# Filler matmuls on the tensor engine in the prompt-attention unit loop

A Trainium2 kernel in raw Bass, reviewed for correctness before it was run.

## The reference

~~~python
import jax, jax.numpy as jnp
from jax import lax
import numpy as np
D_MODEL = 1024
BATCH = 1
SEQ = 512
DEPTH = 2
DEC_BATCH = 8
DEC_SEQ = 1
PAST_LEN = 1024
PAGE_SIZE = 128
N_HEADS = 16
HEAD_DIM = D_MODEL // N_HEADS
N_KV_HEADS = 4
GROUP = N_HEADS // N_KV_HEADS
ROPE_FRACTION = 4
ROPE_THETA = 500000.0
N_IDX_HEADS = 8
IDX_DIM = 64
TOPK_MAX = 256
D_FF = 2816
CONV_W = 3
Q_BLOCK = 128
N_MIXERS = 2
N_A_LAYERS = (DEPTH + 1) // 2
N_B_LAYERS = DEPTH // 2
EPS = 1e-6
FORGET_BIAS_MEAN = 4.0
QKV_COLS = (N_HEADS + 2 * N_KV_HEADS) * HEAD_DIM
IN_A_COLS = QKV_COLS + N_IDX_HEADS * IDX_DIM + IDX_DIM + N_IDX_HEADS
IN_B_COLS = QKV_COLS + N_HEADS
A_SPLITS = (N_HEADS * HEAD_DIM, (N_HEADS + N_KV_HEADS) * HEAD_DIM, QKV_COLS,
            QKV_COLS + N_IDX_HEADS * IDX_DIM, QKV_COLS + N_IDX_HEADS * IDX_DIM + IDX_DIM)
B_SPLITS = (N_HEADS * HEAD_DIM, (N_HEADS + N_KV_HEADS) * HEAD_DIM, QKV_COLS)
kernel_name = 'hybrid_dsa_fox_convffn_adaln_step'
def rmsnorm(x, g):
    xf = x.astype(jnp.float32)
    y = xf * lax.rsqrt(jnp.mean(xf * xf, axis=-1, keepdims=True) + EPS)
    return (y * g.astype(jnp.float32)).astype(x.dtype)
def adaln(c, w, b):
    m = jax.nn.silu(c) @ w + b
    return jnp.split(m[:, None, :], 6, axis=-1)
def modulate(h, shift, scale):
    return h * (1 + scale) + shift
def rope_partial(x, pos):
    rd = x.shape[-1] // ROPE_FRACTION
    half = rd // 2
    inv_freq = ROPE_THETA ** (-jnp.arange(half, dtype=jnp.float32) / half)
    ang = pos.astype(jnp.float32)[:, None] * inv_freq[None, :]
    cos = jnp.cos(ang)[:, None, :]
    sin = jnp.sin(ang)[:, None, :]
    xf = x.astype(jnp.float32)
    x1, x2 = xf[..., :half], xf[..., half:rd]
    rot = jnp.concatenate([x1 * cos - x2 * sin, x1 * sin + x2 * cos], axis=-1).astype(x.dtype)
    return jnp.concatenate([rot, x[..., rd:]], axis=-1)
def paged_past(cache, layer, page_table):
    g = cache[layer, page_table]
    return g.reshape((g.shape[0], g.shape[1] * g.shape[2]) + g.shape[3:])
def dsa_project(h, w_in, pos):
    B, T, _ = h.shape
    q, k, v, iq, ik, iw = jnp.split(h @ w_in, A_SPLITS, axis=-1)
    q = rope_partial(q.reshape(B, T, N_HEADS, HEAD_DIM), pos)
    k = rope_partial(k.reshape(B, T, N_KV_HEADS, HEAD_DIM), pos)
    v = v.reshape(B, T, N_KV_HEADS, HEAD_DIM)
    iq = rope_partial(iq.reshape(B, T, N_IDX_HEADS, IDX_DIM), pos)
    ik = rope_partial(ik.reshape(B, T, 1, IDX_DIM), pos)[:, :, 0]
    return q, k, v, iq, ik, iw
def dsa_attend(q, iq, iw, qpos, k, v, ik, kpos, n_sel):
    B, Tq = q.shape[:2]
    f32 = jnp.float32
    dots = jnp.einsum('bqhd,bsd->bqhs', iq.astype(f32), ik.astype(f32))
    score = jnp.einsum('bqhs,bqh->bqs', jax.nn.relu(dots), iw.astype(f32))
    causal = kpos[None, :] <= qpos[:, None]
    score = jnp.where(causal[None], score, -jnp.inf)
    top_score, idx = lax.top_k(score, n_sel)
    valid = jnp.isfinite(top_score)
    ks = jax.vmap(lambda a, i: a[i])(k, idx)
    vs = jax.vmap(lambda a, i: a[i])(v, idx)
    qg = q.reshape(B, Tq, N_KV_HEADS, GROUP, HEAD_DIM).astype(f32)
    logits = jnp.einsum('bqkgd,bqnkd->bqkgn', qg, ks.astype(f32)) * (HEAD_DIM ** -0.5)
    logits = jnp.where(valid[:, :, None, None, :], logits, -jnp.inf)
    p = jax.nn.softmax(logits, axis=-1)
    o = jnp.einsum('bqkgn,bqnkd->bqkgd', p.astype(vs.dtype), vs)
    return o.reshape(B, Tq, N_HEADS * HEAD_DIM)
def dsa_prompt(h, w_in, w_o):
    B, T, _ = h.shape
    pos = jnp.arange(T)
    q, k, v, iq, ik, iw = dsa_project(h, w_in, pos)
    n_sel = min(TOPK_MAX, T // 4)
    def block(start):
        sl = lambda a: lax.dynamic_slice_in_dim(a, start, Q_BLOCK, axis=1)
        qpos = start + jnp.arange(Q_BLOCK)
        return dsa_attend(sl(q), sl(iq), sl(iw), qpos, k, v, ik, pos, n_sel)
    o = lax.map(block, jnp.arange(0, T, Q_BLOCK))
    o = jnp.swapaxes(o, 0, 1).reshape(B, T, N_HEADS * HEAD_DIM)
    return o @ w_o, k, v, ik
def dsa_sample(h, w_in, w_o, k_past, v_past, ik_past):
    B, T, _ = h.shape
    qpos = PAST_LEN + jnp.arange(T)
    q, k, v, iq, ik, iw = dsa_project(h, w_in, qpos)
    k_all = jnp.concatenate([k_past.astype(k.dtype), k], axis=1)
    v_all = jnp.concatenate([v_past.astype(v.dtype), v], axis=1)
    ik_all = jnp.concatenate([ik_past.astype(ik.dtype), ik], axis=1)
    L = k_all.shape[1]
    n_sel = min(TOPK_MAX, L // 4)
    o = dsa_attend(q, iq, iw, qpos, k_all, v_all, ik_all, jnp.arange(L), n_sel)
    return o @ w_o, k, v, ik
def fox_project(h, w_in, b_f):
    B, T, _ = h.shape
    q, k, v, fg = jnp.split(h @ w_in, B_SPLITS, axis=-1)
    logf = jax.nn.log_sigmoid(fg.astype(jnp.float32) + b_f.astype(jnp.float32))
    return (q.reshape(B, T, N_HEADS, HEAD_DIM), k.reshape(B, T, N_KV_HEADS, HEAD_DIM),
            v.reshape(B, T, N_KV_HEADS, HEAD_DIM), logf)
def fox_attend(q, cq, qpos, k, v, ck, kpos):
    B, Tq = q.shape[:2]
    L = k.shape[1]
    f32 = jnp.float32
    qg = q.reshape(B, Tq, N_KV_HEADS, GROUP, HEAD_DIM).astype(f32)
    logits = jnp.einsum('bqkgd,bskd->bkgqs', qg, k.astype(f32)) * (HEAD_DIM ** -0.5)
    cq_ = cq.reshape(B, Tq, N_KV_HEADS, GROUP).transpose(0, 2, 3, 1)[..., :, None]
    ck_ = ck.reshape(B, L, N_KV_HEADS, GROUP).transpose(0, 2, 3, 1)[..., None, :]
    logits = logits + (cq_ - ck_)
    causal = kpos[None, :] <= qpos[:, None]
    p = jax.nn.softmax(jnp.where(causal, logits, -jnp.inf), axis=-1)
    o = jnp.einsum('bkgqs,bskd->bqkgd', p.astype(v.dtype), v)
    return o.reshape(B, Tq, N_HEADS * HEAD_DIM)
def fox_prompt(h, w_in, b_f, w_o):
    B, T, _ = h.shape
    q, k, v, logf = fox_project(h, w_in, b_f)
    c = jnp.cumsum(logf, axis=1)
    pos = jnp.arange(T)
    def block(start):
        sl = lambda a: lax.dynamic_slice_in_dim(a, start, Q_BLOCK, axis=1)
        qpos = start + jnp.arange(Q_BLOCK)
        return fox_attend(sl(q), sl(c), qpos, k, v, c, pos)
    o = lax.map(block, jnp.arange(0, T, Q_BLOCK))
    o = jnp.swapaxes(o, 0, 1).reshape(B, T, N_HEADS * HEAD_DIM)
    return o @ w_o, k, v, logf
def fox_sample(h, w_in, b_f, w_o, k_past, v_past, logf_past):
    B, T, _ = h.shape
    q, k, v, logf = fox_project(h, w_in, b_f)
    k_all = jnp.concatenate([k_past.astype(k.dtype), k], axis=1)
    v_all = jnp.concatenate([v_past.astype(v.dtype), v], axis=1)
    c = jnp.cumsum(jnp.concatenate([logf_past.astype(jnp.float32), logf], axis=1), axis=1)
    L = k_all.shape[1]
    qpos = PAST_LEN + jnp.arange(T)
    o = fox_attend(q, c[:, L - T:], qpos, k_all, v_all, c, jnp.arange(L))
    return o @ w_o, k, v, logf
def conv_ffn(h, w_up, conv_w, conv_b, w_down, buf):
    T = h.shape[1]
    a, b = jnp.split(h @ w_up, 2, axis=-1)
    ext = jnp.concatenate([buf.astype(a.dtype), a], axis=1)
    conv = conv_b + sum(ext[:, i:i + T] * conv_w[i] for i in range(CONV_W))
    y = (jax.nn.silu(conv) * b) @ w_down
    return y, ext[:, T:]
def setup_inputs(seed: int = 0) -> dict:
    key = jax.random.key(seed)
    k = jax.random.split(key, 32)
    f32 = jnp.float32
    nrm = lambda kk, shape, s: jax.random.normal(kk, shape, f32) * s
    n_pages = PAST_LEN // PAGE_SIZE
    n_used = DEC_BATCH * n_pages
    n_pool = n_used + (n_used + 3) // 4
    page_table = jax.random.permutation(k[0], n_pool)[:n_used].reshape(DEC_BATCH, n_pages).astype(jnp.int32)
    kv_a = (N_A_LAYERS, n_pool, PAGE_SIZE, N_KV_HEADS, HEAD_DIM)
    kv_b = (N_B_LAYERS, n_pool, PAGE_SIZE, N_KV_HEADS, HEAD_DIM)
    d_in = D_MODEL ** -0.5
    return {
        'x_prompt': nrm(k[1], (BATCH, SEQ, D_MODEL), 1.0),
        'x_sample': nrm(k[2], (DEC_BATCH, DEC_SEQ, D_MODEL), 1.0),
        'cache_k_a': nrm(k[3], kv_a, 1.0),
        'cache_v_a': nrm(k[4], kv_a, 1.0),
        'cache_kidx_a': nrm(k[5], (N_A_LAYERS, n_pool, PAGE_SIZE, IDX_DIM), 1.0),
        'cache_k_b': nrm(k[6], kv_b, 1.0),
        'cache_v_b': nrm(k[7], kv_b, 1.0),
        'cache_logf_b': jax.nn.log_sigmoid(FORGET_BIAS_MEAN + nrm(k[8], (N_B_LAYERS, n_pool, PAGE_SIZE, N_HEADS), 0.5)),
        'state_conv': nrm(k[9], (DEPTH, DEC_BATCH, CONV_W - 1, D_FF), 1.0),
        'page_table': page_table,
        'c_prompt': nrm(k[10], (BATCH, D_MODEL), 1.0),
        'c_sample': nrm(k[11], (DEC_BATCH, D_MODEL), 1.0),
        'w_ada': nrm(k[12], (DEPTH, D_MODEL, 6 * D_MODEL), 0.5 * d_in),
        'b_ada': nrm(k[13], (DEPTH, 6 * D_MODEL), 0.02),
        'g_mix': 1.0 + nrm(k[14], (DEPTH, D_MODEL), 0.02),
        'g_ffn': 1.0 + nrm(k[15], (DEPTH, D_MODEL), 0.02),
        'w_in_a': nrm(k[16], (N_A_LAYERS, D_MODEL, IN_A_COLS), d_in),
        'w_o_a': nrm(k[17], (N_A_LAYERS, N_HEADS * HEAD_DIM, D_MODEL), (N_HEADS * HEAD_DIM) ** -0.5),
        'w_in_b': nrm(k[18], (N_B_LAYERS, D_MODEL, IN_B_COLS), d_in),
        'b_f': FORGET_BIAS_MEAN + nrm(k[19], (N_B_LAYERS, N_HEADS), 0.5),
        'w_o_b': nrm(k[20], (N_B_LAYERS, N_HEADS * HEAD_DIM, D_MODEL), (N_HEADS * HEAD_DIM) ** -0.5),
        'w_up': nrm(k[21], (DEPTH, D_MODEL, 2 * D_FF), d_in),
        'conv_w': nrm(k[22], (DEPTH, CONV_W, D_FF), CONV_W ** -0.5),
        'conv_b': nrm(k[23], (DEPTH, D_FF), 0.02),
        'w_down': nrm(k[24], (DEPTH, D_FF, D_MODEL), D_FF ** -0.5),
        'g_final': 1.0 + nrm(k[25], (D_MODEL,), 0.02),
    }
def reference(x_prompt, x_sample, cache_k_a, cache_v_a, cache_kidx_a, cache_k_b, cache_v_b,
              cache_logf_b, state_conv, page_table, c_prompt, c_sample, w_ada, b_ada, g_mix,
              g_ffn, w_in_a, w_o_a, w_in_b, b_f, w_o_b, w_up, conv_w, conv_b, w_down, g_final):
    xp, xs = x_prompt, x_sample
    B = xp.shape[0]
    ka_p, va_p, ia_p, kb_p, vb_p, lb_p, cv_p = [], [], [], [], [], [], []
    ka_s, va_s, ia_s, kb_s, vb_s, lb_s, cv_s = [], [], [], [], [], [], []
    for i in range(DEPTH):
        mp = adaln(c_prompt, w_ada[i], b_ada[i])
        ms = adaln(c_sample, w_ada[i], b_ada[i])
        hp = modulate(rmsnorm(xp, g_mix[i]), mp[0], mp[1])
        hs = modulate(rmsnorm(xs, g_mix[i]), ms[0], ms[1])
        j = i // N_MIXERS
        if i % N_MIXERS == 0:
            op, k1, v1, i1 = dsa_prompt(hp, w_in_a[j], w_o_a[j])
            os_, k2, v2, i2 = dsa_sample(hs, w_in_a[j], w_o_a[j],
                                         paged_past(cache_k_a, j, page_table),
                                         paged_past(cache_v_a, j, page_table),
                                         paged_past(cache_kidx_a, j, page_table))
            ka_p.append(k1); va_p.append(v1); ia_p.append(i1)
            ka_s.append(k2); va_s.append(v2); ia_s.append(i2)
        else:
            op, k1, v1, l1 = fox_prompt(hp, w_in_b[j], b_f[j], w_o_b[j])
            os_, k2, v2, l2 = fox_sample(hs, w_in_b[j], b_f[j], w_o_b[j],
                                         paged_past(cache_k_b, j, page_table),
                                         paged_past(cache_v_b, j, page_table),
                                         paged_past(cache_logf_b, j, page_table))
            kb_p.append(k1); vb_p.append(v1); lb_p.append(l1)
            kb_s.append(k2); vb_s.append(v2); lb_s.append(l2)
        xp = xp + mp[2] * op
        xs = xs + ms[2] * os_
        hp = modulate(rmsnorm(xp, g_ffn[i]), mp[3], mp[4])
        hs = modulate(rmsnorm(xs, g_ffn[i]), ms[3], ms[4])
        fp, bp = conv_ffn(hp, w_up[i], conv_w[i], conv_b[i], w_down[i],
                          jnp.zeros((B, CONV_W - 1, D_FF), hp.dtype))
        fs, bs = conv_ffn(hs, w_up[i], conv_w[i], conv_b[i], w_down[i], state_conv[i])
        xp = xp + mp[5] * fp
        xs = xs + ms[5] * fs
        cv_p.append(bp); cv_s.append(bs)
    y_prompt = rmsnorm(xp, g_final)
    y_sample = rmsnorm(xs, g_final)
    return (y_prompt, y_sample,
            jnp.stack(ka_p), jnp.stack(va_p), jnp.stack(ia_p),
            jnp.stack(kb_p), jnp.stack(vb_p), jnp.stack(lb_p), jnp.stack(cv_p),
            jnp.stack(ka_s), jnp.stack(va_s), jnp.stack(ia_s),
            jnp.stack(kb_s), jnp.stack(vb_s), jnp.stack(lb_s), jnp.stack(cv_s))
_drawn_inputs = setup_inputs
def setup_inputs(seed=0):
    import zlib
    import numpy as np
    out = dict(_drawn_inputs(seed))
    spreads = {}
    factors = {'cache_logf_b': 39.029, 'g_mix': 2.72, 'g_ffn': 2.886, 'conv_b': 8.0, 'g_final': 7.765}
    for name, (base, spread) in spreads.items():
        noise = np.random.default_rng([zlib.crc32(name.encode()), seed]).standard_normal(out[name].shape)
        drawn = base * np.exp(spread * noise) if base else spread * noise
        out[name] = __import__('jax').numpy.asarray(drawn.astype(out[name].dtype))
    for name, factor in factors.items():
        out[name] = (out[name] * factor).astype(out[name].dtype)
    return out
~~~

## The kernel before

This version passed the check below.

Parts that the change does not touch are left out, as marked.

~~~python
from contextlib import ExitStack
import numpy as np
import concourse.bass as bass
from concourse import mybir
F32 = mybir.dt.float32
F32R = mybir.dt.float32r
I32 = mybir.dt.int32
ALU = mybir.AluOpType
ACT = mybir.ActivationFunctionType
AX = mybir.AxisListType
ds = bass.ds
P = 128
D = 1024
SEQ = 512
NS = 8
TOK = SEQ + NS
HT = TOK // 2
KC = D // P
NH, NKV, HD = 16, 4, 64
GR = NH // NKV
NIH = 8
PAST, PAGE = 1024, 128
NPG = PAST // PAGE
FF = 2816
FC = FF // P
CW = 3
DEPTH = 2
QKV = (NH + 2 * NKV) * HD
IN_A = QKV + NIH * HD + HD + NIH
IN_B = QKV + NH
NSEL_P = 128
NSEL_S = 256
QT = SEQ // P
EPS = 1e-6
SCALE = HD ** -0.5
NEG = -1e30
TAKEN = -3e38
NCV = (FC + 3) // 4
NADA = 6 * D // P
CC = 9
PC = 256
R = 4
HK = 4
K_ID, K_ROT, K_COS, K_SIN = 0, 128, 256, 256 + TOK
K_TRI = K_SIN + TOK
K_CAU = K_TRI + 896
# ... lines 47 to 51 left out
K_SUM = K_B16 + 1
K_PG = K_SUM + 32
K_LOW = K_PG + 128
K_UPP = K_LOW + 1
K_HG = K_UPP + 1
K_N = K_HG + NKV
# ... lines 58 to 61 left out
NSC = 18
NUP = 8 + NSC
W = 16
SECTIONS = [("ada0a", [(s, W) for s in (0, 1, 2, 3)], 2),
# ... lines 66 to 87 left out
GROUPS = [(0, FC - 16), (FC - 16, 8), (FC - 8, 8)]
GATHERED = ("kidx", "K0", "V0", "logf", "K1", "V1")
DIRECT = ("fg1", "ada0a", "ada0b", "ada1h", "ada1")
def _ring_counts():
    fills, out = [1] * R, {}
    value = {True: [0] * R, False: [0] * R}
    for name, body, turns in SECTIONS:
        val, per_f, per_v = value[name in GATHERED], [0] * R, [0] * R
# ... lines 96 to 103 left out
RING = _ring_counts()
# ... lines 105 to 119 left out
HALVES = _half_counts()
# ... lines 121 to 124 left out
CREDITED = [f"ring_free{s}" for s in range(R)] + ["w_used", "w_used", "tk_step", "sk_evac", "sk_dots", "sk_dots", "up_c3", "up_c3", "up_acv", "up_acv"] + \
    ["at_pair", "at_s", "at_ot", "at_q", "at_qall"] + ["sp_ka"] * 2 + ["sp_kb0", "sp_kb1"] * 3 + ["sp_qkb"] + \
    ["up_afree", "up_bfree"] * 2 + [f"dn{l}_free" for l in range(DEPTH)] * 4
STORES = [6, 9, 13, 16, 17]
def build(nc, I, O):
    with ExitStack() as ctx:
        def sb(name, shape, dt=F32):
            return ctx.enter_context(nc.sbuf_tensor(name, shape, dt))[tuple(slice(0, n) for n in shape)]
        sems = {}
        def S(name):
            if name not in sems:
                sems[name] = ctx.enter_context(nc.semaphore(name))
            return sems[name]
        ps = ctx.enter_context(nc.psum_tensor("ps", [P, 8, 512], F32))
# ... lines 139 to 152 left out
        def shared(*tiles):
            with ExitStack() as own:
                out = [own.enter_context(nc.sbuf_tensor(name, shape, dt))[tuple(slice(0, n) for n in shape)] for name, shape, dt in tiles]
            return out
        hH, hL = shared(("hH", [P, KC, TOK], F32R), ("hL", [P, KC, TOK], F32R))
        kmore = sb("kmore", [P, 2 * KC * TOK])
        wH = sb("wH", [P, 2, HK, PC], F32R)
# ... lines 160 to 174 left out
        A_N = 19900
# ... lines 176 to 196 left out
        OT = part(KC * TOK).rearrange("p (k t) -> p k t", k=KC)
# ... lines 198 to 226 left out
        PT = part(2 * SEQ).rearrange("p (b c) -> p b c", b=2)
# ... lines 228 to 299 left out
        ENG = ("pe", "act", "dve", "pool")
# ... lines 301 to 383 left out
        def mm_tile(pe, h, t, p, k0, nk, first, last, wait=None):
            for kc in range(nk):
                if wait is not None:
                    wait(k0 + kc)
                for n, (w, mov) in enumerate(((wH, hH), (wH, hL), (wL, hH))):
                    for half in range(2):
                        ins = pe.matmul(ps[:, 2 * p + half, 0:HT], w[:, h, kc, t * P:t * P + P],
# ... lines 391 to 407 left out
        def ada_turn(pe, n, x, bank):
            pe.wait_ge(S("ad_row"), n + 1)
            for m in range(2):
                c = CC * m
                ins = pe.matmul(ps[:, bank, c:c + CC], sq[:, x % 2, m * P:m * P + P], const[:, K_SUM:K_SUM + CC], start=True, stop=True)
            ins.then_inc(S("ad_turn"), 1)
        def ada_row(act, sec, i, j, x, bank):
# ... lines 415 to 440 left out
        NEXT = {1: "up0h", 2: "head1", 3: "up1h"}
# ... lines 442 to 478 left out
        def act_mod(act, n, shift):
            for kc in range(KC + 1):
# ... lines 481 to 486 left out
                if kc >= 1:
                    act.wait_ge(S("rms_v"), n * KC + kc)
                    act.wait_ge(S("rms_s"), n * KC + kc)
                    act.activation(hH[:, kc - 1, :], hT[:, kc - 1, :], ACT.Copy).then_inc(S("rms_hi"), 1)
        def pool_mod(pool, n, shift):
            pool.wait_ge(S("rms_mod"), n + 1)
# ... lines 493 to 500 left out
        def dve_mod(dve, n):
            for kc in range(KC + 2):
                if n and kc < KC:
                    normed(dve, n, kc)
                if kc >= 2:
                    dve.wait_ge(S("rms_hi"), n * KC + kc - 1)
                    dve.tensor_tensor(hL[:, kc - 2, :], hT[:, kc - 2, :], hH[:, kc - 2, :].bitcast(F32), ALU.subtract)\
                        .then_inc(S("rms_lo"), 1)
        def split_input(pe, n):
            return lambda kc: pe.wait_ge(S("rms_lo"), n * KC + kc + 1)
        TILES = [[(0, 0, P, "k"), (0, P, P, "k"), (1, 0, P, "v"), (1, P, P, "v"), (2, 0, 72, "ikw"),
# ... lines 512 to 538 left out
        def pe_fsum(pe):
            pe.wait_ge(S("fg_raw"), 1)
            pick = const[:, K_SUM + NH:K_SUM + 2 * NH]
            for q in range(QT):
                pe.matmul(ps[:, 5, q * NH:q * NH + NH], fgraw[:, q * P:q * P + P], pick, start=True, stop=True)
            pe.matmul(ps[0:NS, 5, QT * NH:QT * NH + NH], fgraw[:, SEQ:TOK], pick, start=True, stop=True).then_inc(S("fg_sum"), 1)
        def pe_past(pe):
            slot, before, _ = fill("logf", 0, 0)
# ... lines 547 to 609 left out
        def pe_head(pe, l):
            tag, sec = f"hd{l}", f"head{l}"
            T = TILES[l]
            for t in range(len(T) + 2):
# ... lines 614 to 625 left out
                if 0 <= u < len(T) and rotates(l, u):
# ... lines 627 to 630 left out
                    for half in range(2):
                        ins = pe.matmul(ps[0:rows, 4 + half, 0:HT], swap[0:rows, 0:rows],
                                        raw[0:rows, u % 3, half * HT:half * HT + HT], start=True, stop=True)
                    ins.then_inc(S(f"{tag}_rot"), 1)
                u = t - 2
# ... lines 636 to 652 left out
        def act_head(act, l):
            tag = f"hd{l}"
            T = TILES[l]
# ... lines 656 to 707 left out
        def dve_head(dve, l):
            tag = f"hd{l}"
            T = TILES[l]
# ... lines 711 to 745 left out
        def pool_head(pool, l):
            tag = f"hd{l}"
            T = TILES[l]
# ... lines 749 to 765 left out
        NPAIR = 3 * NIH // 2
        SAMPLE_OPS = [("turn", 0)] + [op for b in range(NS - 1) for op in (("turn", b + 1), ("dots", b))] + [("dots", NS - 1)]
        def pe_score(pe):
# ... lines 769 to 778 left out
                    pe.sem_inc(S(f"ring_free{s}"), 1)
            def dots(b):
                if b == 0:
                    pe.wait_ge(S("sk_qz"), 1)
                pe.wait_ge(S("sk_evac"), b + 2)
                for e in range(2):
                    lo = HD * e
                    ins = pe.matmul(ps[0:64, 6 + e, :], iqz[lo:lo + HD, 64 * b:64 * b + 64], ikb[lo:lo + HD, b % 2, :],
                                    start=(b == 0), stop=(b == NS - 1))
                ins.then_inc(S("sk_dots"), 1)
            for u in range(NPAIR):
                qt, hp = u // 4 + 1, u % 4
                w = (qt + 1) * P
                if u >= 1:
                    pe.wait_ge(S("sc_relu"), u)
                for o in range(2):
                    lo = HD * o
                    ins = pe.matmul(ps[:, o, 0:w], iqN[lo:lo + HD, hp, qt * P:qt * P + P], ikT[lo:lo + HD, 0:w], start=True, stop=True)
                ins.then_inc(S("sc_dot"), 1)
                op, b = SAMPLE_OPS[u]
                (turn if op == "turn" else dots)(b)
                if u % 3 == 2:
                    pe_panel(pe, u // 3)
            for op, b in SAMPLE_OPS[NPAIR:]:
                (turn if op == "turn" else dots)(b)
            pe_panel(pe, NPAIR // 3)
            pe.wait_ge(S("sc_relu"), NPAIR)
            pe.wait_ge(S("sk_iwx"), 1)
            pe.transpose(ps[0:64, 0, 0:NS], iwx[0:NS, :], ident[0:NS, 0:NS]).then_inc(S("sk_iwt"), 1)
            for b in range(NS):
                ins = pe.matmul(ps[0:64, 1, 0:1], iqz[0:HD, 64 * b:64 * b + 64], ikT[0:HD, SEQ + b:SEQ + b + 1], start=(b == 0), stop=(b == NS - 1))
            ins.then_inc(S("sk_new"), 1)
            pe_panel(pe, NPAIR // 3 + 1)
            pe.wait_ge(S("sk_rs"), 3)
            pe.wait_ge(S("sk_iwbd"), 1)
            for c in range(2):
                pe.matmul(ps[0:NS, c, :], iwbd[0:64, :], Rsb[:, c * 512:c * 512 + 512], start=True, stop=True)
            pe.matmul(ps[0:NS, 4, 16:17], iwbd[0:64, :], Rsb[:, PAST:PAST + 1], start=True, stop=True).then_inc(S("sk_score"), 1)
            for x in range(NPAIR // 3 + 2, NSC + 1):
                pe_panel(pe, x)
        def pe_panel(pe, x):
            n0 = 8
            if x < NSC:
                ada_panel(pe, "ada0b", 0, x, 2 + x % 2)
            if x >= 1:
                if x >= 2:
                    pe.wait_ge(S("ad_out"), n0 + x - 1)
                ada_turn(pe, n0 + x - 1, x - 1, 5)
        def act_panel(act, x):
            n0 = 8
            if x < NSC:
                if x >= 2:
                    act.wait_ge(S("ad_turn"), n0 + x - 1)
                ada_row(act, "ada0b", 0, x, x, 2 + x % 2)
            if x >= 1:
                ada_result(act, n0 + x - 1, 5)
        def act_score(act):
            def keys(b):
                if b == 0:
                    act.wait_ge(S("stores"), 16 * STORES[0])
                act.wait_ge(S("sk_turn"), b + 1)
                act.wait_ge(S("sk_dots"), b + 1)
                act.activation(ikb[:, b % 2, :], ps[:, 4, :], ACT.Copy).then_inc(S("sk_evac"), 1)
            for u in range(NPAIR):
                w = (u // 4 + 2) * P
                act.wait_ge(S("sc_dot"), u + 1)
                if u >= 2:
                    act.wait_ge(S("sc_acc"), 2 * u - 2)
                act.activation(relu[:, u % 2, :, 0:w], ps[:, 0:2, 0:w], ACT.Relu).then_inc(S("sc_relu"), 1)
                if SAMPLE_OPS[u][0] == "turn":
                    keys(SAMPLE_OPS[u][1])
                if u % 3 == 2:
                    act_panel(act, u // 3)
            for op, b in SAMPLE_OPS[NPAIR:]:
                if op == "turn":
                    keys(b)
            act_panel(act, NPAIR // 3)
            act.wait_ge(S("sk_iwt"), 1)
            act.activation(iwbd[0:64, :], ps[0:64, 0, 0:NS], ACT.Copy).then_inc(S("sk_iwbd"), 1)
            act.wait_ge(S("sk_dots"), 2 + NS)
            for e in range(2):
                act.activation(by_token(Rsb)[:, e:NPG:2, :], ps[0:64, 6 + e, :].rearrange("p (n k) -> p n k", n=4), ACT.Relu).then_inc(S("sk_rs"), 1)
            act.wait_ge(S("sk_new"), 1)
            act.activation(Rsb[:, PAST:PAST + 1], ps[0:64, 1, 0:1], ACT.Relu).then_inc(S("sk_rs"), 1)
            act_panel(act, NPAIR // 3 + 1)
            act.wait_ge(S("sk_score"), 1)
            act.activation(scs[0:NS, 0:PAST].rearrange("p (a c) -> p a c", a=2), ps[0:NS, 0:2, :], ACT.Copy).then_inc(S("sk_scs"), 1)
            act.activation(scs[0:NS, PAST:PAST + 1], ps[0:NS, 4, 16:17], ACT.Copy).then_inc(S("sk_scs"), 1)
            for x in range(NPAIR // 3 + 2, NSC + 1):
                act_panel(act, x)
        def pool_score(pool):
            diag = iqz.rearrange("p (b x) -> p b x", x=64 + NIH)
            for e in range(2):
                for o in range(2):
                    ins = pool.tensor_copy(diag[HD * e:HD * e + HD, :, o:NIH:2],
                                           iqN[HD * o:HD * o + HD, :, SEQ:TOK].rearrange("p h b -> p b h"))
                    if (e, o) != (1, 1):
                        in_turn(pool, ins)
            ins.then_inc(S("sk_qz"), 1)
        def dve_score(dve):
            ch = Chain(dve)
            dve.tensor_tensor(iwx[0:NS, :].rearrange("p (b h) -> p b h", h=NIH), const[0:NS, K_E8:K_E8 + 64].rearrange("p (b h) -> p b h", h=NIH),
                              ikws[0:NS, HD:72].unsqueeze(1).to_broadcast([NS, NS, NIH]), ALU.mult).then_inc(S("sk_iwx"), 1)
            for u in range(3 * NIH):
                qt, h = u // NIH + 1, u % NIH
                w = (qt + 1) * P
                dve.wait_ge(S("sc_relu"), u // 2 + 1)
                iw, x = ikw[:, qt, HD + h:HD + h + 1], relu[:, u // 2 % 2, u % 2, 0:w]
                if h == 0:
                    ins = dve.tensor_scalar(sc[:, qt - 1, 0:w], x, iw, None, ALU.mult)
                else:
                    ins = dve.scalar_tensor_tensor(out=sc[:, qt - 1, 0:w], in0=x, scalar=iw, in1=sc[:, qt - 1, 0:w], op0=ALU.mult, op1=ALU.add)
                ins.then_inc(S("sc_acc"), 1)
                dve.wait_ge(S("sc_acc"), u + 1)
                if h == NIH - 1:
                    ch.link(dve.tensor_tensor(sc[:, qt - 1, 0:w], sc[:, qt - 1, 0:w], const[:, K_CAU + SEQ - w:K_CAU + SEQ], ALU.add))
        def dve_topk(dve):
            ch = Chain(dve)
            dve.tensor_copy(maskP[:, 0, 0:P], const[:, K_CAU + SEQ - P:K_CAU + SEQ])
            for qt in range(1, QT):
                w = (qt + 1) * P
                scores, m8 = sc[:, qt - 1, 0:w], small[:, 16:24]
                for n in range(NSEL_P // 8):
                    ch.link(dve.max(m8, scores))
                    ch.link(dve.match_replace(scores, m8, scores, TAKEN))
                dve.tensor_scalar(maskP[:, qt, 0:w], sc[:, qt - 1, 0:w], 0.5 * TAKEN, NEG, ALU.is_gt, ALU.mult)
        KB_BANKS = (0, 1, 2, 3, 6, 7)
        NU = QT * GR
        QPARTS = {3: (0, 1), 4: (2, 3), 5: (4, 5), 6: (6, 7), 9: (8,), 10: (9,), 11: (10, 11), 12: (12,), 13: (13,), 14: (14, 15)}
        QPAIR = 3
        def pe_qpart(pe, sec, i, n, part):
            t, h, kc = part // 8, part // HK % 2, part % HK
            if h + kc == 0:
                pe.wait_ge(S("at_pair"), n * 2 + (t + 1))
            if t == 0 and kc == 0:
                half_ready(pe, sec, i, 0, h)
            for m, (w, mov) in enumerate(((wH, hH), (wH, hL), (wL, hH))):
                for half in range(2):
                    ins = pe.matmul(ps[:, 2 * QPAIR + half, 0:HT], w[:, h, kc, t * P:t * P + P],
                                    mov[:, HK * h + kc, half * HT:half * HT + HT],
                                    start=(h + kc + m == 0), stop=(h == 1 and kc == HK - 1 and m == 2))
            if kc == HK - 1:
                if t == 1:
                    ins.then_inc(S("w_used"), 1)
                elif h == 1:
                    ins.then_inc(S("at_mm"), 1)
        def pe_qrot(pe, n, t):
            pe.wait_ge(S("at_raw"), n * 2 + (t + 1))
            for half in range(2):
                ins = pe.matmul(ps[:, 2 * QPAIR + half, 0:HT], swap, raw2[:, t, half * HT:half * HT + HT], start=True, stop=True)
            ins.then_inc(S("at_rot"), 1)
        def pe_turn(pe, pages, c, bank):
            for n in range(4):
                ins = pe.transpose(ps[:, bank, n * P:n * P + P], turned_keys(pages, c)[:, n, :], ident)
            return ins
        def pe_busy(pe, bank, n):
            for _ in range(n):
                pe.matmul(ps[:, bank, 0:PC], wH[:, 0, 0, 0:P], wH[:, 0, 1, :], start=True, stop=True)
        def pe_keys(pe, l, m):
            s = panel_ready(pe, f"K{l}", 0, m // 4)
            pe.wait_ge(S("sp_ka"), m + 1 + 16 * l)
            pe_busy(pe, 2 * QPAIR + m % 2, 4)
            pe_turn(pe, pages_view(s, PC), m % 4, 2 * QPAIR + m % 2).then_inc(S("sp_kat"), 1)
        def act_keys(act, l, m):
            act.wait_ge(S("sp_kat"), m + 1 + 16 * l)
            s = fill(f"K{l}", 0, m // 4)[0]
            act.activation(turned_keys(pages_view(s, PC), m % 4), ps[:, 2 * QPAIR + m % 2, :].rearrange("p (n t) -> p n t", t=P), ACT.Copy)\
                .then_inc(S("sp_ka"), 1)
        def pe_units(pe, l, g, n, nxt):
            K = HD + NH
            pe.wait_ge(S("at_q"), n * 2 + 3)
            for u in range(NU + 5):
                if u < NU:
                    qt, hh = u // GR, u % GR
                    w = (qt + 1) * P
                    if u >= 2:
                        pe.wait_ge(S("at_sm"), n * NU + (u - 1))
                    pe.matmul(ps[:, u % 2, 0:w], qst[0:K, hh, qt * P:qt * P + P],
                              kaug[0:K, ds(g, 1), 0:w].rearrange("p o t -> p (o t)"), start=True, stop=True).then_inc(S("at_s"), 1)
                v = u - 2
                if 0 <= v < NU:
                    qt = v // GR
                    pe.wait_ge(S("at_p"), n * NU + (v + 1))
                    if v >= 2:
                        pe.wait_ge(S("at_pt"), n * NU + (v - 1))
                    for kb in range(qt + 1):
                        ins = pe.transpose(ps[:, 2 + v % 2, kb * P:kb * P + P], Pr[:, v % 2, kb * P:kb * P + P], ident)
                    ins.then_inc(S("at_tr"), 1)
                v = u - 3
                if 0 <= v < NU:
                    qt, hh = v // GR, v % GR
                    pe.wait_ge(S("at_pt"), n * NU + (v + 1))
                    if hh == 0 and qt >= 1:
                        pe.wait_ge(S("at_on"), n * QT + qt)
                    for kb in range(qt + 1):
                        ins = pe.matmul(ps[:, 4, hh * HD:hh * HD + HD], PT[:, v % 2, kb * P:kb * P + P],
                                        Vt[:, kb, ds(g * HD, HD)], start=(kb == 0), stop=(kb == qt))
                    ins.then_inc(S("at_o"), 1)
                v = u - 5
                if 0 <= v < NU and v % GR == GR - 1:
                    qt = v // GR
                    pe.wait_ge(S("at_on"), n * QT + (qt + 1))
                    pe.wait_ge(S("at_ot"), n * QT + (qt + 1))
                    for t in range(2):
                        ins = pe.transpose(ps[:, 5, t * P:t * P + P], On[:, qt % 2, t * P:t * P + P], ident)
                    ins.then_inc(S("at_otr"), 1)
                if nxt is not None:
                    for part in QPARTS.get(u, ()):
                        pe_qpart(pe, f"q{l}", nxt, n + 1, part)
                    if l == 0 and u in (8, 16):
                        pe_qrot(pe, n + 1, u // 16)
                elif u < NU:
                    pe_keys(pe, l, u)
        def pe_attn(pe, l):
            n0 = l * NKV
            for t in range(2):
                for part in range(8):
                    pe_qpart(pe, f"q{l}", 0, n0, 8 * t + part)
                if l == 0:
                    pe_qrot(pe, n0, t)
            with pe.Fori(0, NKV - 1) as g:
                pe_units(pe, l, g, g + n0, g + 1)
            pe_units(pe, l, NKV - 1, n0 + NKV - 1, None)
        def act_raw(act, l, i, n, t):
            if t == 0:
                act.wait_ge(S("at_mm"), n + 1)
            else:
                act.wait_ge(S("w_used"), used(f"q{l}", i, 0))
            act.wait_ge(S("at_q"), n * 2 + 1)
            act.activation(v520(raw2[:, t, :]), pair(QPAIR), ACT.Copy).then_inc(S("at_raw"), 1)
            if l == 1:
                act.wait_ge(S("at_raw"), n * 2 + (t + 1))
                act.sem_inc(S("at_pair"), 1)
        def to_qst(eng, copy, l, n, t):
            eng.wait_ge(S("at_s"), n * NU + 1)
            eng.wait_ge(S("at_qall"), n + 1)
            copy(qst[0:HD, 2 * t, :], raw2[0:HD, t, :])
            copy(qst[0:HD, 2 * t + 1, :], raw2[HD:P, t, :]).then_inc(S("at_q"), 1)
        def act_attn(act, l):
            n0 = l * NKV
            def to_place(n):
                if l == 0:
                    act.wait_ge(S("at_rope"), n * 2 + 1)
                else:
                    act.wait_ge(S("at_raw"), n * 2 + 1)
                to_qst(act, lambda out, x: act.activation(out, x, ACT.Copy), l, n, 0)
            def units(n, nxt):
                for u in range(NU + 2):
                    if u < NU:
                        w = (u // GR + 1) * P
                        act.wait_ge(S("at_nm"), n * NU + (u + 1))
                        if u >= 2:
                            act.wait_ge(S("at_tr"), n * NU + (u - 1))
                        act.activation(Pr[:, u % 2, 0:w], Sm[:, u % 2, 0:w], ACT.Exp, bias=nm[:, u:u + 1],
                                       accum_out=lsum[:, u:u + 1]).then_inc(S("at_p"), 1)
                    v = u - 2
                    if 0 <= v:
                        w = (v // GR + 1) * P
                        act.wait_ge(S("at_tr"), n * NU + (v + 1))
                        if v >= 2:
                            act.wait_ge(S("at_o"), n * NU + (v - 1))
                        act.activation(PT[:, v % 2, 0:w], ps[:, 2 + v % 2, 0:w], ACT.Copy).then_inc(S("at_pt"), 1)
                    if nxt is not None:
                        if u < 2:
                            split_high(act, f"q{l}", nxt, 0, u)
                        if u in (7, 15):
                            act_raw(act, l, nxt, n + 1, u // 15)
                    elif 1 <= u <= NU:
                        act_keys(act, l, u - 1)
                if nxt is not None:
                    to_place(n + 1)
            if l == 0:
                for h in range(2):
                    split_high(act, "q0", 0, 0, h)
            else:
                act_cum(act)
            for t in range(2):
                act_raw(act, l, 0, n0, t)
            to_place(n0)
            with act.Fori(0, NKV - 1) as g:
                units(g + n0, g + 1)
            units(n0 + NKV - 1, None)
        def dve_attn(dve, l):
            n0 = l * NKV
            def rope(n, t):
                dve.wait_ge(S("at_raw"), n * 2 + (t + 1))
                dve.tensor_tensor(sq[:, 0, :], raw2[:, t, :], const[:, K_COS:K_COS + TOK], ALU.mult).then_inc(S("at_rp"), 1)
                dve.wait_ge(S("at_rot"), n * 2 + (t + 1))
                dve.tensor_tensor(v520(sq[:, 1, :]), pair(QPAIR), v520(const[:, K_SIN:K_SIN + TOK]), ALU.mult).then_inc(S("at_pair"), 1)
                dve.wait_ge(S("at_rp"), n * 2 + (t + 1))
                dve.wait_ge(S("at_pair"), n * 2 + (t + 2))
                dve.tensor_tensor(raw2[:, t, :], sq[:, 0, :], sq[:, 1, :], ALU.add).then_inc(S("at_rope"), 1)
                dve.wait_ge(S("at_rope"), n * 2 + (t + 1))
            def to_place(n):
                if l == 1:
                    dve.wait_ge(S("at_raw"), n * 2 + 2)
                to_qst(dve, dve.tensor_copy, l, n, 1)
            def outputs(g, n, qt):
                dve.wait_ge(S("at_o"), n * NU + (qt * GR + GR))
                dve.reciprocal(rl[:, qt * GR:qt * GR + GR], lsum[:, qt * GR:qt * GR + GR]).then_inc(S("at_rl"), 1)
                dve.wait_ge(S("at_rl"), n * QT + (qt + 1))
                dve.tensor_tensor(On[:, qt % 2, :].rearrange("p (h d) -> p h d", h=GR),
                                  ps[:, 4, 0:PC].rearrange("p (h d) -> p h d", h=GR),
                                  rl[:, qt * GR:qt * GR + GR].unsqueeze(2).to_broadcast([P, GR, HD]), ALU.mult)\
                    .then_inc(S("at_on"), 1)
            def turned_outputs(g, n, qt):
                dve.wait_ge(S("at_otr"), n * QT + (qt + 1))
                dve.tensor_copy(OT[:, ds(g * 2, 2), qt * P:qt * P + P], ps[:, 5, 0:PC].rearrange("p (t c) -> p t c", t=2))\
                    .then_inc(S("at_ot"), 1)
            def units(g, n, nxt):
                for u in range(NU + 4):
                    if u >= GR + 3 and (u - 4) % GR == GR - 1:
                        qt = (u - 4) // GR
                        outputs(g, n, qt)
                    if u < NU:
                        qt, hh = u // GR, u % GR
                        w = (qt + 1) * P
                        mask = maskP[:, qt, 0:w] if l == 0 else const[:, K_CAU + SEQ - w:K_CAU + SEQ]
                        dve.wait_ge(S("at_s"), n * NU + (u + 2))
                        if u >= 2:
                            dve.wait_ge(S("at_p"), n * NU + (u - 1))
                        settle(dve)
                        dve.tensor_tensor_reduce(Sm[:, u % 2, 0:w], ps[:, u % 2, 0:w], mask, SCALE, -3e38, ALU.add, ALU.max, mx[:, u:u + 1])\
                            .then_inc(S("at_sm"), 1)
                        dve.wait_ge(S("at_sm"), n * NU + (u + 1))
                        if l == 0:
                            dve.tensor_scalar(nm[:, u:u + 1], mx[:, u:u + 1], -1.0, None, ALU.mult).then_inc(S("at_nm"), 1)
                        else:
                            c = cq[:, qt, ds(g * GR + hh, 1)]
                            dve.tensor_tensor(mx[:, u:u + 1], mx[:, u:u + 1], c, ALU.add).then_inc(S("at_mc"), 1)
                            dve.wait_ge(S("at_mc"), g * NU + (u + 1))
                            dve.tensor_tensor(nm[:, u:u + 1], c, mx[:, u:u + 1], ALU.subtract).then_inc(S("at_nm"), 1)
                    if l == 0 and u < NU:
                        dve.wait_ge(S("tk_step"), n * NU + (u + 1))
                        settle(dve, 1)
                        if u % 2 == 0:
                            dve.max(small[0:NS, 0:8], scs[0:NS, :]).then_inc(S("tk_step"), 1)
                        else:
                            dve.match_replace(scs[0:NS, :], small[0:NS, 0:8], scs[0:NS, :], TAKEN).then_inc(S("tk_step"), 1)
                    if u >= 2 * GR + 3 and (u - 4) % GR == GR - 1:
                        turned_outputs(g, n, (u - 4) // GR - 1)
                    if nxt is not None:
                        if l == 0 and u in (9, 17):
                            rope(n + 1, u // 17)
                        if u == 17:
                            to_place(n + 1)
                turned_outputs(g, n, QT - 1)
            if l == 0:
                for h in range(2):
                    split_low(dve, "q0", 0, 0, h)
                for t in range(2):
                    rope(n0, t)
            else:
                dve_cum(dve)
            to_place(n0)
            with dve.Fori(0, NKV - 1) as g:
                units(g, g + n0, g + 1)
            units(NKV - 1, n0 + NKV - 1, None)
            if l == 0:
                assert 4 * NU == 2 * NSEL_S // 8
                dve.wait_ge(S("tk_step"), 1 + 4 * NU)
                dve.tensor_scalar(scs[0:NS, :], scs[0:NS, :], 0.5 * TAKEN, NEG, ALU.is_gt, ALU.mult)
        def pool_attn(pool, l):
            K = I[f"cache_k_{'ab'[l]}"]
            for j in range(3):
                gather(pool, f"K{l}", 0, j, K, j)
            for g in range(NKV):
# ... lines 1146 to 1160 left out
        def pe_samp(pe, l):
            for c in range(2):
                if l == 0:
                    pe.matmul(ps[:, 4 + c, :], const[0:NS, K_E16:K_E16 + P], by_token(biasS)[0:NS, 4 * c:4 * c + 4, :], start=True, stop=False)
                else:
                    pe.matmul(ps[:, 4 + c, :], ident, by_token(biasS)[:, 4 * c:4 * c + 4, :], start=True, stop=False)
            def scores(c, s, keys):
                for x in range(4):
# ... lines 1169 to 1189 left out
            for c in range(2):
                pe.matmul(ps[:, 4 + c, :], zeros, const[:, 0:512], start=False, stop=True)
            for n in range(4):
                half, s = n // 2, n % 2
                ins = pe.matmul(ps[:, 6, 0:NS], Qz[:, half, 4 * s:4 * s + 4, :].rearrange("p b c -> p (b c)"), knT[:, half, :],
                                start=(n == 0), stop=(n == 3))
            if l == 0:
                ins = pe.matmul(ps[:, 6, 16:17], const[0:NS, K_E16:K_E16 + P], maskS[0:NS, :], start=True, stop=True)
            ins.then_inc(S("sp_logits"), 1)
            pe.wait_ge(S("sp_e"), 2 + 2 * l)
# ... lines 1200 to 1207 left out
            for s in (0, 1):
# ... lines 1209 to 1215 left out
                for n in range(NPG):
                    for x in range(4):
                        q = 32 * x
                        ins = pe.matmul(ps[q:q + 32, 7, s * PC:s * PC + PC], PTs[:, n, q:q + 32], panels[x][:, n, :], start=False, stop=False)
                        if s == 0 and n == NPG - 1:
                            panel_used(ins, slots[x])
            pe.matmul(ps[:, 7, :], zeros, const[:, 0:512], start=False, stop=True).then_inc(S("sp_ov"), 1)
            pe.wait_ge(S("sp_ovs"), 1 + l)
            for half in range(2):
# ... lines 1225 to 1230 left out
        def act_samp(act, l):
# ... lines 1232 to 1243 left out
            for h in range(2):
                act.activation(hH[:, HK * h:HK * h + HK, 0:SEQ], OT[:, HK * h:HK * h + HK, 0:SEQ], ACT.Copy).then_inc(S("o_hi"), 1)
        def pool_samp(pool, l):
            V = I[f"cache_v_{'ab'[l]}"]
# ... lines 1248 to 1253 left out
        def o_low(dve, l, n, cols):
            k = slice(0, KC) if n == 2 else slice(HK * n, HK * n + HK)
            dve.wait_ge(S("o_hi"), 3 * l + n + 1)
            dve.tensor_tensor(hL[:, k, cols], OT[:, k, cols], hH[:, k, cols].bitcast(F32), ALU.subtract).then_inc(S("o_lo"), 1)
        def dve_samp(dve, l):
            ch = Chain(dve)
# ... lines 1260 to 1308 left out
        def act_out(act, l):
            act.activation(hH[:, :, SEQ:TOK], OT[:, :, SEQ:TOK], ACT.Copy).then_inc(S("o_hi"), 1)
            for j in range(4):
                for h in range(2):
# ... lines 1313 to 1325 left out
        def pe_up(pe, l):
            tag = f"up{l}"
            def two(sec, i, q, k, wait=None):
# ... lines 1329 to 1337 left out
                half_ready(pe, sec, i, 2 * q + 1, 0)
                mm_half(pe, 0, (1, 3), 0, HK, True, False)
                pe.wait_ge(S("up_afree"), k * 2 + 4)
                for x in range(2):
                    ada_panel(pe, asec, i, 2 * q + x, x)
                half_ready(pe, sec, i, 2 * q + 1, 1)
                mm_tile(pe, 1, 0, 1, HK, HK, False, True)
                for x in range(2):
                    ada_turn(pe, k * 2 + (NUP + x), x, 4 + x)
                mm_tile(pe, 1, 1, 3, HK, HK, False, True).then_inc(S("w_used"), 1)
            two(f"{tag}h", 0, 0, 0, split_input(pe, 2 * l + 1))
            with pe.Fori(0, 5) as i:
# ... lines 1350 to 1466 left out
        def act_group(act, l, i, n, h):
            g0, nk = GROUPS[n][0] + HK * h, halves_of(n)[h][1]
            if i == 0:
                act.wait_ge(S("up_bfree"), l * FC + 2 + g0 + nk)
            act.activation(hH[:, HK * h:HK * h + nk, :], gT[:, g0:g0 + nk, :], ACT.Copy).then_inc(S("g_hi"), 1)
        def dve_group(dve, l, i, n, h):
            g0, nk = GROUPS[n][0] + HK * h, halves_of(n)[h][1]
            dve.wait_ge(S("g_hi"), (2 * l + i) * 6 + 2 * n + h + 1)
            dve.tensor_tensor(hL[:, HK * h:HK * h + nk, :], gT[:, g0:g0 + nk, :], hH[:, HK * h:HK * h + nk, :].bitcast(F32), ALU.subtract)\
                .then_inc(S("g_lo"), 1)
        def act_down(act, l):
# ... lines 1478 to 1510 left out
        FIN_GROUPS = 2 * QT + 2
        @block.tensor
        def _(pe):
# ... lines 1514 to 1531 left out
            pe.wait_ge(S("pr_tab"), 1)
            pe.matmul(ps[:, 1, 256:256 + NS], const[0:NPG, K_PG:K_PG + P], tablef[:, :], start=True, stop=True).then_inc(S("pr_pages"), 1)
            phase_end(pe, "pe")
            pe_rms(pe, 0)
# ... lines 1536 to 1569 left out
        def _(act):
            act.dma_start(xload, I["x_prompt"][0].rearrange("(t p) d -> p t d", p=P)).then_inc(S("in_x"), 16)
            act.dma_start(xsload[0:NS, :], I["x_sample"].rearrange("b o d -> (b o) d")).then_inc(S("in_x"), 16)
            for l in range(DEPTH):
                act.dma_start(crow[20 * l:20 * l + 16, :], I["state_conv"][l].rearrange("b w f -> (b w) f")).then_inc(S("in_conv"), 16)
                act.dma_start(crow[20 * l + 16:20 * l + 19, :], I["conv_w"][l]).then_inc(S("in_conv"), 16)
                act.dma_start(crow[20 * l + 19:20 * l + 20, :], I["conv_b"][l:l + 1, :]).then_inc(S("in_conv"), 16)
            act.dma_start(table[:, :], I["page_table"].rearrange("b j -> j b"), allow_slow_non_contiguous=True).then_inc(S("in_table"), 16)
            act.dma_start(bfb[:, :], I["b_f"].partition_broadcast(P)).then_inc(S("in_bf"), 16)
            act.wait_ge(S("pr_vec"), 1)
# ... lines 1580 to 1762 left out
_POOL_PAGES = None
_INS = ["x_prompt", "x_sample", "cache_k_a", "cache_v_a", "cache_kidx_a", "cache_k_b", "cache_v_b", "cache_logf_b",
        "state_conv", "page_table", "c_prompt", "c_sample", "w_ada", "b_ada", "g_mix", "g_ffn", "w_in_a", "w_o_a",
        "w_in_b", "b_f", "w_o_b", "w_up", "conv_w", "conv_b", "w_down", "g_final"]
_OUTS = [("y_p", (SEQ, D), (1, SEQ, D)), ("y_s", (NS, D), (NS, 1, D)),
# ... lines 1768 to 1775 left out
def kernel(**inputs):
# ... lines 1777 to 1780 left out
    def give(name, a):
        a = np.ascontiguousarray(a)
        arrays[f"in_{name}"] = a
        I[name] = nc.dram_tensor(f"in_{name}", a.shape, mybir.dt.from_np(a.dtype), kind="ExternalInput").ap()
# ... lines 1785 to 1792 left out
    for name, shape, _ in _OUTS:
        O[name] = nc.dram_tensor(f"out_{name}", shape, F32, kind="ExternalOutput").ap()
# ... lines 1795 to 1798 left out
~~~

## The change

The change keeps the tensor engine busy through the thin steps of the attention unit pipeline, so that its clock does not fall back while it waits for the softmax engines. At eight chosen steps of each group that still prepares a following group, `pe_beat` issues four dummy matmuls from resident `hH` data. The products go into the upper half of PSUM bank 5, which the unit loop does not otherwise use, and nothing reads them. No semaphore is added or counted differently.

~~~diff
--- before.py
+++ after.py
@@ -930,11 +930,15 @@
         def pe_turn(pe, pages, c, bank):
             for n in range(4):
                 ins = pe.transpose(ps[:, bank, n * P:n * P + P], turned_keys(pages, c)[:, n, :], ident)
             return ins
+        BUSY = (0, 1, 2, 7, 8, 15, 16, 17)
         def pe_busy(pe, bank, n):
             for _ in range(n):
                 pe.matmul(ps[:, bank, 0:PC], wH[:, 0, 0, 0:P], wH[:, 0, 1, :], start=True, stop=True)
+        def pe_beat(pe, n):
+            for _ in range(n):
+                pe.matmul(ps[:, 5, PC:2 * PC], hH[:, 0, 0:P], hH[:, 1, 0:PC], start=True, stop=True)
         def pe_keys(pe, l, m):
             s = panel_ready(pe, f"K{l}", 0, m // 4)
             pe.wait_ge(S("sp_ka"), m + 1 + 16 * l)
             pe_busy(pe, 2 * QPAIR + m % 2, 4)
@@ -986,8 +990,10 @@
                     for part in QPARTS.get(u, ()):
                         pe_qpart(pe, f"q{l}", nxt, n + 1, part)
                     if l == 0 and u in (8, 16):
                         pe_qrot(pe, n + 1, u // 16)
+                    if u in BUSY:
+                        pe_beat(pe, 4)
                 elif u < NU:
                     pe_keys(pe, l, u)
         def pe_attn(pe, l):
             n0 = l * NKV
~~~

## The check

The check is the build for the chip, then a run in the instruction-level simulator with its race detector on. The run must end, and the outputs must be finite and agree with the reference within bounds. The ways it can end:

A. it passes
B. a data race: two accesses to the same memory (SBUF, PSUM or DRAM) that nothing orders, a PSUM bank conflict among them
C. a semaphore race: a wait that different increments can meet, or an increment or clear that is not ordered with a wait and can change what the wait sees
D. deadlock or hang: instructions wait on each other for ever, whether the build finds the cycle, the simulator stops, or the run times out
E. NaN or inf turns up in an output or on the way
F. wrong values: finite, but they differ from the reference by more than the check allows
G. a read of memory that was never written or still holds another tile's data, or an access out of bounds
H. the build refuses the kernel: no space, an operand or instruction that the hardware rules do not allow, or a check of the builder such as low-precision accumulation
I. the chip stops the program with an error

## The review, before the run

The change adds no increment and no wait. All credit arithmetic (`at_s`, `at_q`, `at_ot`, `at_on`) stays as in the passing version, so a new deadlock or semaphore race is unlikely. What matters is which memory the new matmuls touch and what orders them.

**PSUM bank 5: least trusted.**
- `pe_beat` writes `ps[:, 5, PC:2 * PC]`.
- The output transposes write `ps[:, 5, t * P:t * P + P]`, columns 0 to 255 of the same bank and the same partitions.
- VectorE reads those columns in `turned_outputs` through `ps[:, 5, 0:PC]`.
- Disjoint columns are not enough. The Trainium skill's PSUM page says two engines on one bank and quadrant collide whatever the columns, so each beat must be ordered against each VectorE read.

Bank 5 transposes run at PE steps u = 8, 12, 16 and 20. VectorE reads them at its steps 11, 15 and 19, and once more after its loop. `at_ot` carries one credit.

- **u = 2 and 7:** safe. The score at u = 2 waits `at_sm` for `n * NU + 1`. VectorE reaches that only after the previous group's last `turned_outputs`.
- **u = 8:** safe. The beat follows the transposes, and VectorE's read at step 11 comes after its `at_s` wait for score 11, a later PE instruction.
- **u = 16 and 17:** safe. At u = 16 the PE waits `at_ot` for `n * QT + 3`, so `turned_outputs(1)` is done. `turned_outputs(2)` comes after `outputs(3)`, which waits for the last `at_o` from u = 18.
- **u = 15:** not ordered.
  - The PE has waited for `at_sm` through unit 13, `at_p` through unit 13, and `at_on` at `n * QT + 3`.
  - That last increment comes from `outputs(2)` at the start of VectorE's step 15. `turned_outputs(1)` comes later in that same step.
  - VectorE in turn has waited only for score 15, issued before the beat. The `at_ot` wait that would close this is at u = 16, one step late.
- **u = 0 and 1 of trips 1 and 2:** not ordered.
  - At u = 20 the PE issues the last transposes. VectorE then runs `turned_outputs(QT - 1)`.
  - The next trip starts with `pe.wait_ge(S("at_q"), n * 2 + 3)`. VectorE's share of that was raised at its step 17, before this read.
  - Neither step has an `at_sm` wait, because `u >= 2` guards it. The next `at_ot` wait is at u = 8.
  - Four 256-column matmuls can therefore write bank 5 while VectorE copies 256 columns out of it. The transposes release the copy just before the beats, so real overlap in time is likely.

**`hH` as operand.** It was written before the attention phase, and the q projections already read it behind the same waits, so read-after-write is fine. `hH` and `hL` come from `shared`, which releases their space, and `kmore` with exactly `2 * KC * TOK` columns is allocated next, so it aliases them. The last projection part of the third trip is at u = 14, but beats at 15 to 17 still read `hH`. If the elided gather into `kmore` is released by that last `w_used`, its DMA write races with these reads. The code shown does not settle this. The later `act_samp` write to `hH` is safe, because it follows ScalarE's waits on the last group's PE work.

**Written bits.** `start=True` clears the bank's bits. The transposes do not accumulate across beats, and bank 4's accumulation is in another bank, so no sum is lost.

**Shapes and dtypes.** F32R operands with 128 stationary and 256 moving columns and an fp32 output match the existing `pe_busy`. The output fits one bank.

**Values.** The beat results are never read. Nothing is read uninitialised.

**Other bank 5 users.** `pe_samp` writes it from the PE in program order. Among the rest, `ada_turn` and `pe_fsum` finish before the `at_q` of the attention that follows them can be met.

The existing `pe_busy` writes a bank that `sp_ka` has just released. `pe_beat` has no such wait.

A 0.11, B 0.79, C 0.01, D 0.01, E 0.01, F 0.02, G 0.02, H 0.02, I 0.01.

Forecast: B

## The result

The version failed with a data race.

~~~text
PsumBankConflict: PSUM bank conflict (core 0): DVE READ(ps) and the earlier PE WRITE(ps) both use PSUM bank 5, partitions 0-31, and nothing orders them: the earlier instruction is PE instruction #1206 and engine DVE is only synchronized with PE instructions through #1194. Two engines may not access one 2048-byte PSUM bank within the same 32-partition quadrant at the same time, reads included and whether or not their bytes overlap (here partitions 0-127 on PE and 0-127 on DVE): the bank is one single-ported RAM per partition and the hardware does not arbitrate. On trn2 the NEFF runs to completion and NRT reports TRAINIUM_NC_ERROR_TYPE_PSUM_COLLISION (NRT_EXEC_COMPLETED_WITH_ERR, code 1004), a colliding read can return corrupted data and a colliding Activation or DVE write is mostly dropped; measured for every pairing of a PE write, an Activation read or write and a DVE read or write in one block, clean across quadrants and across banks. Order the two with a semaphore wait, or put them on different banks. (neuron-cc's scheduler fences such pairs, in a pass concourse does not run; Tile serializes the accesses to each PSUM bank.)
Prior Instruction I-2034 :  PE Matmult out=[dt.float32@ps_set+2816:[[4096, 128], [1, 256]]] in=[dt.float32r@hH_set+520:[[4160, 128], [1, 256]], dt.float32r@hH_set:[[4160, 128], [1, 128]]] start_tensor_calc=True stop_tensor_calc=True tile_size=(128, 128) tile_position=(0, 0) 
Current Instruction I-11609 : DVE TensorCopy out=[dt.float32@arena_set:R[DVE_tmp_11614][[19900, 128], [520, 2], [1, 128]]] in=[dt.float32@ps_set+2560:[[4096, 128], [1, 256]]]  update:S[at_ot]++1
~~~

## The repair

A later version passed the same check. Against the failing version:

~~~diff
--- before.py
+++ after.py
@@ -925,25 +925,24 @@
         def pe_qrot(pe, n, t):
             pe.wait_ge(S("at_raw"), n * 2 + (t + 1))
             for half in range(2):
                 ins = pe.matmul(ps[:, 2 * QPAIR + half, 0:HT], swap, raw2[:, t, half * HT:half * HT + HT], start=True, stop=True)
             ins.then_inc(S("at_rot"), 1)
         def pe_turn(pe, pages, c, bank):
             for n in range(4):
                 ins = pe.transpose(ps[:, bank, n * P:n * P + P], turned_keys(pages, c)[:, n, :], ident)
             return ins
-        BUSY = (0, 1, 2, 7, 8, 15, 16, 17)
         def pe_busy(pe, bank, n):
             for _ in range(n):
                 pe.matmul(ps[:, bank, 0:PC], wH[:, 0, 0, 0:P], wH[:, 0, 1, :], start=True, stop=True)
-        def pe_beat(pe, n):
+        def pe_beat(pe, bank, n):
             for _ in range(n):
-                pe.matmul(ps[:, 5, PC:2 * PC], hH[:, 0, 0:P], hH[:, 1, 0:PC], start=True, stop=True)
+                pe.matmul(ps[:, bank, 0:PC], hH[:, 0, 0:P], hH[:, 1, 0:PC], start=True, stop=True)
         def pe_keys(pe, l, m):
             s = panel_ready(pe, f"K{l}", 0, m // 4)
             pe.wait_ge(S("sp_ka"), m + 1 + 16 * l)
             pe_busy(pe, 2 * QPAIR + m % 2, 4)
             pe_turn(pe, pages_view(s, PC), m % 4, 2 * QPAIR + m % 2).then_inc(S("sp_kat"), 1)
         def act_keys(act, l, m):
             act.wait_ge(S("sp_kat"), m + 1 + 16 * l)
             s = fill(f"K{l}", 0, m // 4)[0]
             act.activation(turned_keys(pages_view(s, PC), m % 4), ps[:, 2 * QPAIR + m % 2, :].rearrange("p (n t) -> p n t", t=P), ACT.Copy)\
@@ -956,21 +955,23 @@
                     qt, hh = u // GR, u % GR
                     w = (qt + 1) * P
                     if u >= 2:
                         pe.wait_ge(S("at_sm"), n * NU + (u - 1))
                     pe.matmul(ps[:, u % 2, 0:w], qst[0:K, hh, qt * P:qt * P + P],
                               kaug[0:K, ds(g, 1), 0:w].rearrange("p o t -> p (o t)"), start=True, stop=True).then_inc(S("at_s"), 1)
                 v = u - 2
                 if 0 <= v < NU:
                     qt = v // GR
-                    pe.wait_ge(S("at_p"), n * NU + (v + 1))
                     if v >= 2:
                         pe.wait_ge(S("at_pt"), n * NU + (v - 1))
+                        if nxt is not None:
+                            pe_beat(pe, 2 + v % 2, 3)
+                    pe.wait_ge(S("at_p"), n * NU + (v + 1))
                     for kb in range(qt + 1):
                         ins = pe.transpose(ps[:, 2 + v % 2, kb * P:kb * P + P], Pr[:, v % 2, kb * P:kb * P + P], ident)
                     ins.then_inc(S("at_tr"), 1)
                 v = u - 3
                 if 0 <= v < NU:
                     qt, hh = v // GR, v % GR
                     pe.wait_ge(S("at_pt"), n * NU + (v + 1))
                     if hh == 0 and qt >= 1:
                         pe.wait_ge(S("at_on"), n * QT + qt)
@@ -985,20 +986,18 @@
                     pe.wait_ge(S("at_ot"), n * QT + (qt + 1))
                     for t in range(2):
                         ins = pe.transpose(ps[:, 5, t * P:t * P + P], On[:, qt % 2, t * P:t * P + P], ident)
                     ins.then_inc(S("at_otr"), 1)
                 if nxt is not None:
                     for part in QPARTS.get(u, ()):
                         pe_qpart(pe, f"q{l}", nxt, n + 1, part)
                     if l == 0 and u in (8, 16):
                         pe_qrot(pe, n + 1, u // 16)
-                    if u in BUSY:
-                        pe_beat(pe, 4)
                 elif u < NU:
                     pe_keys(pe, l, u)
         def pe_attn(pe, l):
             n0 = l * NKV
             for t in range(2):
                 for part in range(8):
                     pe_qpart(pe, f"q{l}", 0, n0, 8 * t + part)
                 if l == 0:
                     pe_qrot(pe, n0, t)
~~~

## Which parts matter

Each of these was run through the same check:

- only the part of the repair at lines 994 to 995 (from `if u in BUSY:`) of the failing version: passed the check

## Why

**The fault.** `pe_beat` writes `ps[:, 5, PC:2 * PC]`. VectorE reads the other half of that bank in `turned_outputs`, through `ps[:, 5, 0:PC]`. Bank 5 is shared by both on all 128 partitions, so the separate columns do not help. The beats wait for nothing of their own, so each depends on waits that happen to surround it. Most of the steps in `BUSY` are covered; u = 15 and the pair u = 0, 1 are not.

**How the message arises.**
- In the tool's text, `ps_set+2816` is 5 * 512 + 256, which is the beat's output. The read at `ps_set+2560` with `update:S[at_ot]++1` is the copy in `turned_outputs`.
- At VectorE step 15 the order is `outputs(2)`, the `at_s` wait for score 15, the softmax work of unit 15, then `turned_outputs(1)`. Its latest knowledge of the PE is score 15.
- On the PE, step 15 issues score 15, four transposes for v = 13, four matmuls for v = 12, then four beats. `QPARTS` has no entry for 15. The last beat is therefore 12 instructions after score 15.
- The tool gives #1206 against #1194, a distance of 12. Across a trip boundary the same count gives at most 10: from the last `at_otr` transpose, a score and four beats at u = 0, then the same at u = 1.
- This count takes one instruction per matmul or transpose and none for waits. That numbering rule is not shown, but under it the message is the u = 15 site.

In the other direction, the PE at step 15 has waited for `at_on` at `n * QT + 3`. `outputs(2)` raises that before `turned_outputs(1)` in the same VectorE step. The `at_ot` wait that covers the read comes only at u = 16.

**The second site.** Beats at u = 0 and 1 of a following trip are not ordered against the previous trip's final `turned_outputs(QT - 1)` by any line shown. The next trip opens with the `at_q` wait, and VectorE raised its share at step 17. The tool's message does not name this site, and it was not run separately.

**The repair.** The run of parts decides: removing only `if u in BUSY:` and `pe_beat(pe, 4)` passed. That ends every beat into bank 5, so it removes the race, along with the filler work.

The full repair keeps filler work. It calls `pe_beat(pe, 2 + v % 2, 3)` just after `pe.wait_ge(S("at_pt"), n * NU + (v - 1))`. That wait shows ScalarE has finished copying unit v - 2 out of the same bank. ScalarE's next read there waits for `at_tr` from the transposes that follow the beats on the PE. Both directions are ordered, so this is a cure, not a silenced check.

Moving the `at_p` wait below the beats lets them run while the PE would wait for the softmax; it is not needed against the race. Deleting `BUSY` drops a tuple that nothing uses any more, and the changed signature of `pe_beat` serves the new call.

**Not settled.** Whether moving only the u = 15 beat would expose the u = 0, 1 site was not run.

## On a chip

The fault can do harm on a chip: the Trainium skill's PSUM page reports that a PE write and a VectorE read on one bank and quadrant raise a collision error when they overlap in time, even at disjoint columns, and that colliding readers mostly get wrong data. Here the reader fills `OT`, so attention outputs could be damaged. Whether the two instructions really overlap in time in this kernel is not shown.

## The review in hindsight

The forecast was right, in letter and in cause. The deciding step was to test each entry of `BUSY` separately against each bank 5 read. At u = 15 the review found that VectorE "has waited only for score 15, issued before the beat", and that the `at_ot` wait "is at u = 16, one step late". The tool's pair #1194 and #1206 fits that statement: score 15 and the fourth beat after it.

The review called a real overlap likely at the trip boundary. By the instruction count the tool reported u = 15 instead, which in the first trip comes before the first trip boundary; the boundary remains unordered in the code shown.

Its other open suspicion was that late beats read `hH` after its space is handed to a gather. The repaired version still reads `hH` in beats up to u = 17 and passed, so that suspicion did not hold for that version.

## What to carry to other kernels

When filler work is added to an engine, treat its output as a real write: list every other engine that uses the same PSUM bank and 32-partition quadrant, whatever the columns, and find an ordering for each placement in the loop, including across the trip boundary. A wait that comes one step later in program order protects nothing before it. A place to consider is right after the wait that shows the bank's last reader is done, and before the same engine's own next write into that bank; check there that each later reader waits for a write issued after the filler, and that the bank holds no live data or open accumulation that the filler would overwrite or clear.
